# A change to a kernel

A Trainium2 kernel in Tile. Each change is traced through the code before it is run; then its result is given, and at the end why.

## The inputs

From the reference program:

~~~python
D_MODEL = 2048
BATCH = 1
SEQ = 512
DEPTH = 1
GRID_W = 64
MIX_DIM = D_MODEL
CONV_DIM = MIX_DIM // 2
NA_HEADS = 16
NA_HEAD_DIM = 64
NA_DIM = NA_HEADS * NA_HEAD_DIM
CONV_K = 31
WIN_H = 8
WIN_W = 16
IN_COLS = 2 * CONV_DIM + 3 * NA_DIM
D_FF = 5632
FFN_K = 3
EPS = 1e-6
kernel_name = "hybrid_conformer_conv_natten_convffn"
_drawn_inputs = setup_inputs
def setup_inputs(seed: int = 0) -> dict:
    key = jax.random.key(seed)
    ks = jax.random.split(key, 18)
    L = DEPTH
    def nrm(k, shape, scale):
        return jax.random.normal(k, shape, jnp.float32) * scale
    return {
        "x": nrm(ks[0], (BATCH, SEQ, D_MODEL), 1.0),
        "attn_norm_g": 1.0 + nrm(ks[1], (L, D_MODEL), 0.02),
        "w_in": nrm(ks[2], (L, D_MODEL, IN_COLS), D_MODEL ** -0.5),
        "conv_dw_w": nrm(ks[3], (L, CONV_K, CONV_DIM), CONV_K ** -0.5),
        "conv_dw_b": nrm(ks[4], (L, CONV_DIM), 0.02),
        "conv_ln_g": 1.0 + nrm(ks[5], (L, CONV_DIM), 0.02),
        "conv_ln_b": nrm(ks[6], (L, CONV_DIM), 0.02),
        "rpb": nrm(ks[7], (L, NA_HEADS, 2 * WIN_H - 1, 2 * WIN_W - 1), 0.1),
        "conv_out_g": 1.0 + nrm(ks[8], (L, CONV_DIM), 0.02),
        "na_out_g": 1.0 + nrm(ks[9], (L, NA_DIM), 0.02),
        "w_out": nrm(ks[10], (L, MIX_DIM, D_MODEL), MIX_DIM ** -0.5),
        "ffn_norm_g": 1.0 + nrm(ks[11], (L, D_MODEL), 0.02),
        "w_up": nrm(ks[12], (L, D_MODEL, 2 * D_FF), D_MODEL ** -0.5),
        "ffn_dw_w": nrm(ks[13], (L, FFN_K, 2 * D_FF), FFN_K ** -0.5),
        "ffn_dw_b": nrm(ks[14], (L, 2 * D_FF), 0.02),
        "w_down": nrm(ks[15], (L, D_FF, D_MODEL), D_FF ** -0.5),
        "final_norm_g": 1.0 + nrm(ks[16], (D_MODEL,), 0.02),
    }
def setup_inputs(seed=0):
    import zlib
    import numpy as np
    out = dict(_drawn_inputs(seed))
    spreads = {}
    factors = {'conv_dw_b': 2.711,
     'conv_ln_g': 4.234,
     'conv_ln_b': 4.912,
     'conv_out_g': 5.575,
     'na_out_g': 5.259,
     'ffn_norm_g': 5.03,
     'ffn_dw_b': 5.051,
     'final_norm_g': 2.902}
    for name, (base, spread) in spreads.items():
        noise = np.random.default_rng([zlib.crc32(name.encode()), seed]).standard_normal(out[name].shape)
        drawn = base * np.exp(spread * noise) if base else spread * noise
        out[name] = __import__('jax').numpy.asarray(drawn.astype(out[name].dtype))
    for name, factor in factors.items():
        out[name] = (out[name] * factor).astype(out[name].dtype)
    return out
~~~

## The kernel

This version passes the check below.

~~~python
from contextlib import ExitStack, contextmanager
import numpy as np
import concourse.bass as bass
import concourse.tile as tile
from concourse import mybir
from concourse.masks import make_identity
from concourse._compat import with_exitstack
F32 = mybir.dt.float32
F32R = mybir.dt.float32r
AF = mybir.ActivationFunctionType
ALU = mybir.AluOpType
AX = mybir.AxisListType
P = 128
D = 2048
S = 512
GW = 64
CONV = 1024
HEADS = 16
DH = 64
NA = 1024
CK = 31
WH = 8
WW = 16
FF = 5632
EPS = 1e-6
KD = D // P
NC_ = CONV // P
NP_ = HEADS // 2
NF = FF // P
U = 8
PAD = CK // 2
KW = 32
BLK = 16
NB = GW // BLK
KC0 = [0, 8, 24, 32]
H = S // 2
CH = 4
NCH = NF // CH
NT = 79
NR = 9
NEG = -1.0e30
ORDER = "aaaqqaqaaaqqaqqq"
NORM_AT = 5
PCOLS = [("g1", KD), ("dww", NC_ * CK), ("dwb", NC_), ("lng", NC_), ("lnb", NC_), ("cog", NC_),
         ("nag", NC_), ("g2", KD), ("fww", 2 * NF * 3), ("fwb", 2 * NF), ("g3", KD)]
POFF = {}
_o = 0
for _n, _w in PCOLS:
    POFF[_n] = _o
    _o += _w
NPAR = _o
@with_exitstack
def layer(ctx: ExitStack, tc: tile.TileContext, xT, w_in, w_out, w_up, w_down, par, tab, out):
    nc = tc.nc
    consts = ctx.enter_context(tc.tile_pool(name="consts", bufs=1))
    wpool = ctx.enter_context(tc.tile_pool(name="w", bufs=3))
    tp = ctx.enter_context(tc.tile_pool(name="t", bufs=NT))
    sm = ctx.enter_context(tc.tile_pool(name="sm", bufs=2))
    dram = ctx.enter_context(tc.tile_pool(name="dram", bufs=1, space=bass.MemoryType.DRAM))
    psm = ctx.enter_context(tc.tile_pool(name="psm", bufs=3, space=bass.MemoryType.PSUM))
    psa = ctx.enter_context(tc.tile_pool(name="psa", bufs=1, space=bass.MemoryType.PSUM))
    @contextmanager
    def shifted(by):
        at = tc.cur_priority
        tc.cur_priority = max(at + by, 0)
        yield
        tc.cur_priority = at + (tc.cur_priority - max(at + by, 0))
    def t2(name, dt=F32):
        return tp.tile([P, S], dt, tag="t2k", name=name)
    def t4(shape, name):
        return wpool.tile(shape, F32, tag="raw", name=name, bufs=NR)
    prm = consts.tile([P, NPAR], F32, name="prm")
    nc.sync.dma_start(prm, par)
    def pc(name, i):
        o = POFF[name] + i
        return prm[:, o:o + 1]
    ones = consts.tile([P, P], F32, name="ones")
    nc.vector.memset(ones, 1.0)
    ident = consts.tile([P, P], F32, name="ident")
    make_identity(nc, ident)
    def raw_unit(src, n):
        raw = t4([P, U * P], "raw")
        return raw, nc.sync.dma_start(raw[:, :n], src)
    def parts(raw, n):
        hi = wpool.tile([P, U * P], F32R, tag="whi", name="whi")
        lo = wpool.tile([P, U * P], F32R, tag="wlo", name="wlo")
        i = nc.scalar.activation(hi[:, :n], raw[:, :n], AF.Copy)
        j = nc.vector.tensor_sub(lo[:, :n], raw[:, :n], hi[:, :n].bitcast(F32))
        return hi, lo, i, j
    def unit(src, n):
        return parts(raw_unit(src, n)[0], n)[:2]
    def mm3(ps, w, wk, mh, ml, start, stop):
        hi, lo = w[:2]
        a = slice(wk * P, (wk + 1) * P)
        nc.tensor.matmul(ps, hi[:, a], mh, start=start, stop=False)
        nc.tensor.matmul(ps, hi[:, a], ml, start=False, stop=False)
        return nc.tensor.matmul(ps, lo[:, a], mh, start=False, stop=stop)
    steps = []
    def tick(behind):
        while steps:
            try:
                with tc.issue_after(behind.ins):
                    next(steps[0])
                return
            except StopIteration:
                steps.pop(0)
    def split(src, g, name):
        h, l = t2(name + "h", F32R), t2(name + "l", F32R)
        nc.scalar.activation(h, src, AF.Copy, scale=g)
        nc.vector.scalar_tensor_tensor(l, src, g, h.bitcast(F32), op0=ALU.mult, op1=ALU.subtract)
        return h, l
    def sum_sq(acc, src, first, to=slice(0, S)):
        if first:
            nc.scalar.activation(acc, src, AF.Square)
        else:
            q = t2("sq")[:, to]
            nc.scalar.activation(q, src, AF.Square)
            nc.vector.tensor_add(acc, acc, q)
    def rsqrt_steps(acc, n, name, to=slice(0, S), keep=True):
        m = (to.stop - to.start) // P
        ps = psa.tile([P, 2, S], F32, tag="sc", name="st")[:, 0]
        for i in range(m):
            nc.tensor.matmul(ps[:, i:i + 1], acc[:, to.start + i * P:to.start + (i + 1) * P], ones[:, 0:1],
                             start=True, stop=True)
        v, r, y = (sm.tile([P, S // P], F32, tag="rs" + c, name="rs" + c)[:, :m] for c in "vry")
        nc.vector.tensor_scalar(v, ps[:, :m], 1.0 / n, EPS, op0=ALU.mult, op1=ALU.add)
        nc.scalar.activation(r, v, AF.Sqrt)
        nc.vector.reciprocal(r, r)
        nc.vector.tensor_mul(y, v, r)
        nc.vector.tensor_mul(y, y, r)
        nc.vector.tensor_scalar(y, y, -0.5, 1.5, op0=ALU.mult, op1=ALU.add)
        nc.vector.tensor_mul(y, y, r)
        dg = t2("dg")
        for i in range(m):
            nc.vector.tensor_scalar(dg[:, i * P:(i + 1) * P], ident, y[:, i:i + 1], None, op0=ALU.mult)
        yield
        ps = psa.tile([P, 2, S], F32, tag="sc", name="st")[:, 0]
        nc.tensor.matmul(ps[:, :m * P], ones, dg[:, :m * P], start=True, stop=True)
        if not keep:
            return ps[:, :m * P]
        res = t2(name)
        nc.scalar.activation(res[:, to], ps[:, :m * P], AF.Copy)
        return res
    def rsqrt_of(*a, **k):
        g = rsqrt_steps(*a, **k)
        while True:
            try:
                next(g)
            except StopIteration as e:
                return e.value
    xs, x1, early = [], [], []
    acc1 = t2("acc1")
    pin = tc.keep_in_program_order
    first = [w_in[n, :, u * U * P:(u + 1) * U * P] for u in range(KD // U) for n in (NC_, 0)]
    for k in range(KD):
        x1.append(t2("x"))
        last = pin(nc.sync.dma_start(x1[k], xT[k]))
        h, l = t2("xh", F32R), t2("xl", F32R)
        pin(nc.scalar.activation(h, x1[k], AF.Copy, scale=pc("g1", k)))
        pin(nc.vector.scalar_tensor_tensor(l, x1[k], pc("g1", k), h.bitcast(F32), op0=ALU.mult, op1=ALU.subtract))
        xs.append((h, l))
        if k in (0, 2, 6, 15):
            raw, i = raw_unit(first[len(early)], U * P)
            pin(i)
            w = parts(raw, U * P)
            pin(w[2])
            pin(w[3])
            early.append(w[:2])
    early = [early[0], early[2], early[1], early[3]]
    rstd, late = [], []
    def stats1():
        for k in range(KD):
            sum_sq(acc1, x1[k], k == 0)
        for _ in range(3):
            yield
        rstd.append((yield from rsqrt_steps(acc1, D, "rstd1")))
    steps.append(stats1())
    def project(n):
        ps = psm.tile([P, S], F32, tag="mm", name="pj")
        for u in range(KD // U):
            w = early.pop(0) if early else unit(w_in[n, :, u * U * P:(u + 1) * U * P], U * P)
            for k in range(U):
                kk = u * U + k
                m = mm3(ps, w, k, xs[kk][0], xs[kk][1], kk == 0, kk == KD - 1)
            tick(m)
            while late:
                late.pop()()
        return ps
    ys, ypair = [], []
    def glu(i):
        pg, pv = project(NC_ + i), project(i)
        late.append(lambda: gated(i, pg, pv))
    def gated(i, pg, pv):
        g = t2("gate")
        nc.vector.tensor_mul(g, pg, rstd[0])
        nc.scalar.activation(g, g, AF.Sigmoid)
        nc.vector.tensor_mul(g, g, rstd[0])
        h = t2("ch")
        nc.vector.tensor_mul(h, pv, g)
        with shifted(600):
            if i % 2 == 0:
                ypair.append(t4([P, 2, S], "y"))
            y = ypair[-1][:, i % 2]
            o = POFF["dww"] + i * CK
            nc.vector.tensor_scalar(y, h, prm[:, o + PAD:o + PAD + 1], pc("dwb", i), op0=ALU.mult, op1=ALU.add)
            for j in range(CK):
                if j != PAD:
                    a, b = max(PAD - j, 0), S + min(PAD - j, 0)
                    nc.vector.scalar_tensor_tensor(y[:, a:b], h[:, a + j - PAD:b + j - PAD], prm[:, o + j:o + j + 1],
                                                   y[:, a:b], op0=ALU.mult, op1=ALU.add)
            ys.append(y)
    def group_a():
        acc = t2("acc")
        nc.vector.tensor_add(acc, ys[0], ys[1])
        for i in range(2, NC_):
            nc.vector.tensor_add(acc, acc, ys[i])
        ps = psa.tile([P, 2, S], F32, tag="sc", name="st")[:, 0]
        nc.tensor.matmul(ps, ones, acc, start=True, stop=True)
        mu = t2("mu")
        nc.vector.tensor_scalar(mu, ps, 1.0 / CONV, None, op0=ALU.mult)
        acc = t2("acc")
        for i in range(NC_):
            nc.vector.tensor_sub(ys[i], ys[i], mu)
            sum_sq(acc, ys[i], i == 0)
        r = rsqrt_of(acc, CONV, "rln")
        acc = t2("acc")
        for i in range(NC_):
            nc.vector.tensor_mul(ys[i], ys[i], r)
            nc.scalar.activation(ys[i], ys[i], AF.Silu, scale=pc("lng", i), bias=pc("lnb", i))
            sum_sq(acc, ys[i], i == 0)
        r = rsqrt_of(acc, CONV, "ra")
        for i in range(NC_):
            nc.vector.tensor_mul(ys[i], ys[i], r)
    aos = []
    acc_na = t2("accna")
    def grid(t, c0, w):
        return t.rearrange("p (r c) -> p r c", c=GW)[:, :, c0:c0 + w]
    def qkv(p):
        got = []
        for j, nm in enumerate("qkv"):
            ps = project(2 * NC_ + j * NP_ + p)
            if nm == "q":
                t = t2(nm)
                by = "p (r b c) -> p r b c"
                nc.vector.tensor_mul(t.rearrange("p (b r c) -> p r b c", b=NB, r=WH),
                                     ps.rearrange(by, b=NB, r=WH), rstd[0].rearrange(by, b=NB, r=WH))
            elif nm == "k":
                t = t2(nm)
                nc.vector.tensor_mul(t, ps, rstd[0])
            else:
                t = [t2("vw").rearrange("p (b k) -> p b k", b=2) for _ in range(NB // 2)]
                for b in range(NB):
                    nc.vector.tensor_mul(t[b // 2][:, b % 2].rearrange("p (r c) -> p r c", c=KW), grid(ps, KC0[b], KW),
                                         grid(rstd[0], KC0[b], KW))
            got.append(t)
        return got
    def attend(p, q, k, v):
        hps = [slice(j * DH, (j + 1) * DH) for j in range(2)]
        vt = []
        for half in range(2):
            ps = psa.tile([P, 4, P], F32, tag="tr", name="trv", bufs=2)
            for c in range(4):
                nc.tensor.transpose(ps[:, c, :], v[half][:, c // 2, c % 2 * P:(c % 2 + 1) * P], ident)
            t = t2("vt").rearrange("p (c k) -> p c k", c=4)
            nc.scalar.activation(t, ps, AF.Copy)
            vt.append(t)
        po = psa.tile([P, S], F32, tag="po", name="po")
        soft = []
        def scores(b0):
            both = psa.tile([P, 2, 2, 2 * P], F32, tag="sc", name="sc")
            for i in range(2):
                b = b0 + i
                for j, hp in enumerate(hps):
                    m = nc.tensor.matmul(both[:, j, i, :], q[hp, b * P:(b + 1) * P], grid(k, KC0[b], KW)[hp],
                                         start=True, stop=True)
                    if i or j:
                        pin(m)
            for j in range(2):
                tb = t2("tab").rearrange("p (i k) -> p i k", i=2)
                i = nc.sync.dma_start(tb, tab[2 * p + j][:, b0 // 2:b0 // 2 + 2])
                if p == 0:
                    pin(i)
                s = t2("s").rearrange("p (i k) -> p i k", i=2)
                nc.vector.scalar_tensor_tensor(s, both[:, j], DH ** -0.5, tb, op0=ALU.mult, op1=ALU.add)
                nm = sm.tile([P, 2], F32, tag="nm", name="nm")
                nc.vector.tensor_reduce(nm, s, axis=AX.X, op=ALU.max, negate=True)
                su = sm.tile([P, 2], F32, tag="su", name="su")
                for i in range(2):
                    nc.scalar.activation(s[:, i], s[:, i], AF.Exp, bias=nm[:, i:i + 1], accum_out=su[:, i:i + 1])
                nc.vector.reciprocal(su, su)
                for i in range(2):
                    nc.scalar.activation(s[:, i], s[:, i], AF.Copy, scale=su[:, i:i + 1])
                soft.append(s)
        pts = []
        def turn():
            pts.clear()
            for j in range(2):
                s = soft.pop(0)
                ps = psa.tile([P, 4, P], F32, tag="tr", name="trp", bufs=2)
                for i in range(2):
                    for ch in range(2):
                        m = nc.tensor.transpose(ps[:, 2 * i + ch, :], s[:, i, ch * P:(ch + 1) * P], ident)
                        if i or j or ch:
                            pin(m)
                pt = t2("pt").rearrange("p (c k) -> p c k", c=4)
                nc.scalar.activation(pt, ps, AF.Copy)
                pts.append(pt)
        def values(b0):
            for i in range(2):
                b = b0 + i
                for ch in range(2):
                    for j in (1, 0):
                        hp = hps[j]
                        m = nc.tensor.matmul(grid(po, b * BLK, BLK)[hp], vt[b // 2][:, 2 * (b % 2) + ch, hp],
                                             pts[j][:, 2 * i + ch, :], start=(ch == 0), stop=(ch == 1))
                        if (i, ch, j) != (0, 0, 1):
                            pin(m)
        yield
        scores(0)
        yield
        yield
        scores(2)
        turn()
        yield
        values(0)
        yield
        turn()
        yield
        values(2)
        ao = t2("ao")
        nc.scalar.activation(ao, po, AF.Copy)
        aos.append(ao)
        sum_sq(acc_na, ao, p == 0)
        yield
    p, n = -1, 0
    for step in ORDER:
        if step == "a":
            if n < 2:
                with tc.issue_after(last.ins):
                    glu(n)
            else:
                glu(n)
            n += 1
            continue
        p += 1
        steps.append(attend(p, *qkv(p)))
        if p == NORM_AT:
            with shifted(50):
                group_a()
    x2 = []
    for d in range(KD):
        xk = t2("x2")
        nc.sync.dma_start(xk, xT[d])
        x2.append(xk)
    def out_half(half, m, after=None):
        for d in range(KD):
            w = unit(w_out[half, d], U * P)
            ps = psm.tile([P, S], F32, tag="mm", name="po2")
            for k in range(U):
                i = mm3(ps, w, k, m[k][0], m[k][1], k == 0, k == U - 1)
            nc.vector.tensor_add(x2[d], x2[d], ps)
            tick(i)
            if after:
                after(d)
    ma = [split(ys[i], pc("cog", i), "ma") for i in range(NC_)]
    mb = []
    def norm_b():
        r = yield from rsqrt_steps(acc_na, NA, "rna")
        for i in range(NP_):
            nc.vector.tensor_mul(aos[i], aos[i], r)
            mb.append(split(aos[i], pc("nag", i), "mb"))
    steps.append(norm_b())
    out_half(0, ma)
    assert not steps
    acc2 = t2("acc2")
    xd = [dram.tile([P, S], F32, name=f"x2d{d}") for d in range(KD)]
    comb = [[] for _ in range(7)]
    def halves(src, c):
        t = t2("xc", F32R)
        nc.scalar.activation(t[:, :H], src, AF.Copy)
        nc.vector.tensor_sub(t[:, H:], src, t[:, :H].bitcast(F32))
        comb[c].append((t[:, :H], t[:, H:]))
    def after(d):
        nc.sync.dma_start(xd[d], x2[d])
        sum_sq(acc2, x2[d], d == 0)
        if d % 2 == 0:
            return
        b = []
        for i in (d - 1, d):
            t = t2("b")
            nc.scalar.activation(t, x2[i], AF.Copy, scale=pc("g2", i))
            b += [t[:, :H], t[:, H:]]
        b11, b12, b21, b22 = b
        t = t2("t")
        t1, t2_ = t[:, :H], t[:, H:]
        nc.vector.tensor_sub(t1, b11, b12)
        nc.vector.scalar_tensor_tensor(t2_, b22, -1.0, t1, op0=ALU.mult, op1=ALU.subtract)
        t = t2("t")
        t3, t4_ = t[:, :H], t[:, H:]
        nc.vector.tensor_sub(t3, b22, b12)
        nc.vector.scalar_tensor_tensor(t4_, t2_, -1.0, b21, op0=ALU.mult, op1=ALU.subtract)
        for c, f in enumerate((b11, t1, t2_, b21, t3, b22, t4_)):
            halves(f, c)
    out_half(1, mb, after)
    rstd2 = []
    def stats2():
        rstd2.append((yield from rsqrt_steps(acc2, D, "rstd2")))
    steps.append(stats2())
    def up(f):
        a11, a21, a22, a12 = (raw_unit(w_up[f, q], U * P)[0] for q in range(4))
        def product(c, w):
            w = parts(w, U * P)
            ps = (psa.tile([P, S], F32, tag="po", name="pu") if c == 6 else
                  psm.tile([P, S], F32, tag="mm", name="pu"))[:, :H]
            for k in range(U):
                m = mm3(ps, w, k, *comb[c][k], k == 0, k == U - 1)
            tick(m)
            return ps
        add = nc.vector.tensor_add
        uu, vv = t2("u"), t2("v")
        u, t, u2 = uu[:, :H], uu[:, H:], vv[:, :H]
        g, v = t2("g"), t2("vl")
        nc.scalar.activation(u, product(0, a11), AF.Copy)
        s_ = t4([P, U * P], "ws")
        add(s_, a21, a22)
        nc.scalar.activation(t, product(1, s_), AF.Copy)
        add(s_, s_, a11)
        add(u2, u, product(2, s_))
        add(t, t, u2)
        add(g[:, :H], u, product(3, a12))
        add(a21, a21, a11)
        ps = product(4, a21)
        add(u2, u2, ps)
        add(v[:, H:], t, ps)
        add(s_, s_, a12)
        add(g[:, H:], t, product(5, s_))
        add(v[:, :H], u2, product(6, a22))
        return g, v
    def conv3(a, n):
        y = t2("uy")
        o = POFF["fww"] + 3 * n
        nc.scalar.activation(y, a, AF.Identity, scale=prm[:, o + 1:o + 2], bias=pc("fwb", n))
        nc.vector.scalar_tensor_tensor(y[:, 1:], a[:, :S - 1], prm[:, o:o + 1], y[:, 1:], op0=ALU.mult, op1=ALU.add)
        nc.vector.scalar_tensor_tensor(y[:, :S - 1], a[:, 1:], prm[:, o + 2:o + 3], y[:, :S - 1],
                                       op0=ALU.mult, op1=ALU.add)
        return y
    def hidden(f):
        g, v = up(f)
        nc.vector.tensor_mul(g, g, rstd2[0])
        nc.vector.scalar_tensor_tensor(v, v, -1.0, rstd2[0], op0=ALU.mult, op1=ALU.mult)
        g, v = conv3(g, f), conv3(v, NF + f)
        nc.scalar.activation(g, g, AF.Silu)
        nc.vector.tensor_mul(g, g, v)
        return g
    def in_two(g):
        h, l = t2("hh", F32R), t2("hl", F32R)
        nc.scalar.activation(h, g, AF.Copy)
        nc.vector.tensor_sub(l, g, h.bitcast(F32))
        return h, l
    def down(f0, hs, ds):
        n = len(hs)
        for d0 in range(ds.start, ds.stop, U // n):
            w = unit(w_down[:, (f0 * KD + d0 * n) * P:(f0 * KD + d0 * n + U) * P], U * P)
            for d in range(d0, d0 + U // n):
                ps = psa.tile([P, S], F32, tag="tr", name="pd", bufs=2)
                for k in range(n):
                    mm3(ps, w, (d - d0) * n + k, *hs[k], k == 0, k == n - 1)
                t = t2("pdc")
                nc.scalar.activation(t, ps, AF.Copy)
                nc.gpsimd.dma_start(xd[d], t, accum_op=ALU.add)
    pend = None
    for c in range(NCH):
        hs = []
        for i in range(CH):
            hs.append(hidden(c * CH + i))
            at = [0, 4, 8, 12, 16] if c < NCH - 1 else [0, 0, 4, 8, 16]
            if pend is not None:
                down(*pend, slice(at[i], at[i + 1]))
        pend = (c * CH, [in_two(h) for h in hs])
    f0, hs = pend
    n = CH
    x2 = []
    for d in range(KD):
        xk = t2("x2")
        nc.sync.dma_start(xk, xd[d])
        x2.append(xk)
    ws = []
    for d0 in range(0, KD, 2):
        raw, _ = raw_unit(w_down[:, (f0 * KD + d0 * n) * P:(f0 * KD + (d0 + 2) * n) * P], 2 * n * P)
        for i in range(2):
            h, l = t2("dh", F32R), t2("dl", F32R)
            o = slice(i * n * P, (i + 1) * n * P)
            nc.scalar.activation(h, raw[:, o], AF.Copy)
            nc.vector.tensor_sub(l, raw[:, o], h.bitcast(F32))
            ws.append((h, l))
    def finish(d, r, to):
        nc.vector.scalar_tensor_tensor(x2[d][:, to], x2[d][:, to], pc("g3", d), r, op0=ALU.mult, op1=ALU.mult)
        nc.sync.dma_start(out[d, :, to], x2[d][:, to])
    done = None
    for t0 in range(0, S, S // 2):
        to = slice(t0, t0 + S // 2)
        acc3 = t2("acc3")
        for d in range(KD):
            ps = psm.tile([P, S], F32, tag="mm", name="pd")[:, to]
            for k in range(n):
                mm3(ps, ws[d], k, hs[k][0][:, to], hs[k][1][:, to], k == 0, k == n - 1)
            nc.vector.tensor_add(x2[d][:, to], x2[d][:, to], ps)
            sum_sq(acc3[:, to], x2[d][:, to], d == 0, to=to)
            if done is not None:
                finish(d, *done)
        done = (rsqrt_of(acc3, D, "rstd3", to=to, keep=False), to)
    for d in range(KD):
        finish(d, *done)
def _cols(a):
    return np.asarray(a).reshape(-1, P).T
def _units(w):
    k, n = w.shape
    return w.reshape(k // P, P, n // P, P).transpose(2, 1, 0, 3).reshape(n // P, P, k)
def kernel(**inputs):
    import concourse.bacc as bacc
    from concourse.bass_utils import run_bass_kernel_spmd
    a = {n: np.asarray(v) for n, v in inputs.items()}
    xT = np.ascontiguousarray(a["x"][0].T).reshape(KD, P, S)
    w_in = np.ascontiguousarray(_units(a["w_in"][0]))
    wo = a["w_out"][0]
    w_out = np.stack([_units(wo[:CONV]), _units(wo[CONV:])])
    w_up = _units(a["w_up"][0])
    wd = a["w_down"][0]
    w_down = np.concatenate([_units(wd[f * P:(f + CH) * P]).transpose(1, 0, 2).reshape(P, -1)
                             for f in range(0, NF, CH)], axis=1)
    wu = w_up.reshape(2, NF, P, KD // 2, 2, P).transpose(1, 0, 4, 2, 3, 5).reshape(NF, 4, P, U * P)
    w_up = np.ascontiguousarray(wu[:, [0, 2, 3, 1]])
    par = np.concatenate([
        _cols(a["attn_norm_g"][0]),
        a["conv_dw_w"][0].T.reshape(NC_, P, CK).transpose(1, 0, 2).reshape(P, -1),
        _cols(a["conv_dw_b"][0]), _cols(a["conv_ln_g"][0]), _cols(a["conv_ln_b"][0]),
        _cols(a["conv_out_g"][0]), _cols(a["na_out_g"][0]), _cols(a["ffn_norm_g"][0]),
        a["ffn_dw_w"][0].T.reshape(2 * NF, P, 3).transpose(1, 0, 2).reshape(P, -1),
        _cols(a["ffn_dw_b"][0]), _cols(a["final_norm_g"])], axis=1)
    rpb = a["rpb"][0]
    qr, qc = np.divmod(np.arange(P), BLK)
    kr, kc = np.divmod(np.arange(2 * P), KW)
    tab = np.full((HEADS, 3, P, 2 * P), NEG, rpb.dtype)
    for kind, b in ((0, 0), (1, 1), (2, 3)):
        c = b * BLK + qc[:, None]
        k = KC0[b] + kc[None, :]
        start = np.clip(c - WW // 2, 0, GW - WW)
        q_, k_ = np.nonzero((k >= start) & (k < start + WW))
        tab[:, kind, q_, k_] = rpb[:, kr[k_] - qr[q_] + WH - 1, (k - c)[q_, k_] + WW - 1]
    tab = np.ascontiguousarray(tab.transpose(0, 2, 1, 3))
    arrays = {"xT": xT, "w_in": w_in, "w_out": w_out, "w_up": w_up, "w_down": w_down,
              "par": np.ascontiguousarray(par), "tab": tab}
    nc = bacc.Bacc("TRN2", target_bir_lowering=False, num_devices=1, dynamic_dma_scratch_size=1024)
    args = [nc.dram_tensor(f"in_{n}", v.shape, mybir.dt.from_np(v.dtype), kind="ExternalInput").ap()
            for n, v in arrays.items()]
    out = nc.dram_tensor("out_T", (KD, P, S), F32, kind="ExternalOutput").ap()
    with tile.TileContext(nc) as tc:
        layer(tc, *args, out)
    r = run_bass_kernel_spmd(nc, [{f"in_{n}": v for n, v in arrays.items()}], core_ids=[0])
    return np.asarray(r.results[0]["out_T"]).reshape(D, S).T[None]
~~~

## The check

Each version is built for the chip and then run in the instruction-level simulator with its race detector on. The run must end, and the outputs must be finite and agree with the reference within bounds. A version can fail by a data race, a semaphore race, a deadlock, NaN or inf, wrong values, a read of memory that it has not written, or a refusal by the build. The simulator fills memory that was never written with NaN and refuses most reads of bytes that still belong to an earlier tile. Tile gives a tile its slot at its first write; tiles of one tag take their slots in the order in which the code first writes them, while other ready work may be reordered; a deadlock over slots is found when the kernel is built. The race detector takes semaphore waits and drains, with what follows from them, as order. Queue order serves between TensorE's matmuls and transposes, except in the row-tile case below; on another engine it does not order a compute instruction's write after an earlier compute instruction's read, whatever the distance. It also counts as data races, when nothing orders them, two engines on one PSUM bank and 32-partition quadrant, reads included; two matmuls from different row tiles of one tiling mode into one bank and quadrant; and two Pool instructions in which different Q7 cores both read or both write the same 16 partitions, the cores being counted from each operand's start partition. A wait on an engine's compute instruction covers its earlier compute instructions. Most reads of SBUF or PSUM bytes last written under another tensor's name are refused, padding included.

## Change 1, to the kernel above

~~~diff
--- before.py
+++ after.py
@@ -38,9 +38,11 @@
 NCH = NF // CH
 NT = 79
 NR = 9
+AHEAD = 1
 NEG = -1.0e30
 ORDER = "aaaqqaqaaaqqaqqq"
-NORM_AT = 5
+NORM_AT = 6
+RA_AFTER = 5
 PCOLS = [("g1", KD), ("dww", NC_ * CK), ("dwb", NC_), ("lng", NC_), ("lnb", NC_), ("cog", NC_),
          ("nag", NC_), ("g2", KD), ("fww", 2 * NF * 3), ("fwb", 2 * NF), ("g3", KD)]
 POFF = {}
@@ -95,15 +97,24 @@
         nc.tensor.matmul(ps, hi[:, a], mh, start=start, stop=False)
         nc.tensor.matmul(ps, hi[:, a], ml, start=False, stop=False)
         return nc.tensor.matmul(ps, lo[:, a], mh, start=False, stop=stop)
-    steps = []
+    steps, asteps = [], []
     def tick(behind):
-        while steps:
-            try:
-                with tc.issue_after(behind.ins):
-                    next(steps[0])
-                return
-            except StopIteration:
-                steps.pop(0)
+        for todo in (steps, asteps):
+            while todo:
+                try:
+                    with tc.issue_after(behind.ins):
+                        next(todo[0])
+                    break
+                except StopIteration:
+                    todo.pop(0)
+    plan, made = [], []
+    def weights():
+        at = weights.at
+        weights.at += 1
+        while len(made) < min(at + 1 + AHEAD, len(plan)):
+            made.append(plan[len(made)]())
+        return made[at]
+    weights.at = 0
     def split(src, g, name):
         h, l = t2(name + "h", F32R), t2(name + "l", F32R)
         nc.scalar.activation(h, src, AF.Copy, scale=g)
@@ -166,7 +177,18 @@
             pin(w[2])
             pin(w[3])
             early.append(w[:2])
-    early = [early[0], early[2], early[1], early[3]]
+    for i in (0, 2, 1, 3):
+        plan.append(lambda i=i: early[i])
+    a_, q_ = iter(range(NC_)), iter(range(NP_))
+    for step in ORDER:
+        i = next(a_ if step == "a" else q_)
+        for n in ((NC_ + i, i) if step == "a" else (2 * NC_ + j * NP_ + i for j in range(3))):
+            for u in range(KD // U):
+                plan.append(lambda n=n, u=u: unit(w_in[n, :, u * U * P:(u + 1) * U * P], U * P))
+    del plan[4:8]
+    for half in range(2):
+        for d in range(KD):
+            plan.append(lambda half=half, d=d: unit(w_out[half, d], U * P))
     rstd, late = [], []
     def stats1():
         for k in range(KD):
@@ -178,7 +200,7 @@
     def project(n):
         ps = psm.tile([P, S], F32, tag="mm", name="pj")
         for u in range(KD // U):
-            w = early.pop(0) if early else unit(w_in[n, :, u * U * P:(u + 1) * U * P], U * P)
+            w = weights()
             for k in range(U):
                 kk = u * U + k
                 m = mm3(ps, w, k, xs[kk][0], xs[kk][1], kk == 0, kk == KD - 1)
@@ -209,11 +231,13 @@
                     nc.vector.scalar_tensor_tensor(y[:, a:b], h[:, a + j - PAD:b + j - PAD], prm[:, o + j:o + j + 1],
                                                    y[:, a:b], op0=ALU.mult, op1=ALU.add)
             ys.append(y)
+    ma, ra = [], []
     def group_a():
         acc = t2("acc")
         nc.vector.tensor_add(acc, ys[0], ys[1])
         for i in range(2, NC_):
             nc.vector.tensor_add(acc, acc, ys[i])
+        yield
         ps = psa.tile([P, 2, S], F32, tag="sc", name="st")[:, 0]
         nc.tensor.matmul(ps, ones, acc, start=True, stop=True)
         mu = t2("mu")
@@ -222,15 +246,19 @@
         for i in range(NC_):
             nc.vector.tensor_sub(ys[i], ys[i], mu)
             sum_sq(acc, ys[i], i == 0)
-        r = rsqrt_of(acc, CONV, "rln")
+        yield
+        yield
+        r = yield from rsqrt_steps(acc, CONV, "rln")
         acc = t2("acc")
         for i in range(NC_):
             nc.vector.tensor_mul(ys[i], ys[i], r)
             nc.scalar.activation(ys[i], ys[i], AF.Silu, scale=pc("lng", i), bias=pc("lnb", i))
+            ma.append(split(ys[i], pc("cog", i), "ma"))
+        for i in range(NC_):
             sum_sq(acc, ys[i], i == 0)
-        r = rsqrt_of(acc, CONV, "ra")
-        for i in range(NC_):
-            nc.vector.tensor_mul(ys[i], ys[i], r)
+        for _ in range(RA_AFTER):
+            yield
+        ra.append((yield from rsqrt_steps(acc, CONV, "ra")))
     aos = []
     acc_na = t2("accna")
     def grid(t, c0, w):
@@ -345,33 +373,37 @@
         p += 1
         steps.append(attend(p, *qkv(p)))
         if p == NORM_AT:
-            with shifted(50):
-                group_a()
+            asteps.append(group_a())
     x2 = []
     for d in range(KD):
         xk = t2("x2")
         nc.sync.dma_start(xk, xT[d])
         x2.append(xk)
-    def out_half(half, m, after=None):
+    def out_half(m, read):
         for d in range(KD):
-            w = unit(w_out[half, d], U * P)
+            w = weights()
             ps = psm.tile([P, S], F32, tag="mm", name="po2")
             for k in range(U):
                 i = mm3(ps, w, k, m[k][0], m[k][1], k == 0, k == U - 1)
-            nc.vector.tensor_add(x2[d], x2[d], ps)
             tick(i)
-            if after:
-                after(d)
-    ma = [split(ys[i], pc("cog", i), "ma") for i in range(NC_)]
-    mb = []
+            read(d, ps)
+    mb, wait = [], []
     def norm_b():
         r = yield from rsqrt_steps(acc_na, NA, "rna")
         for i in range(NP_):
             nc.vector.tensor_mul(aos[i], aos[i], r)
             mb.append(split(aos[i], pc("nag", i), "mb"))
+    def read_a(d, ps):
+        wait.append((d, ps))
+        while ra and wait:
+            d, ps = wait.pop(0)
+            t = t2("oa")
+            nc.vector.tensor_mul(t, ps, ra[0])
+            nc.vector.tensor_add(x2[d], x2[d], t)
     steps.append(norm_b())
-    out_half(0, ma)
-    assert not steps
+    assert len(ma) == NC_
+    out_half(ma, read_a)
+    assert not steps and not asteps and not wait
     acc2 = t2("acc2")
     xd = [dram.tile([P, S], F32, name=f"x2d{d}") for d in range(KD)]
     comb = [[] for _ in range(7)]
@@ -380,7 +412,8 @@
         nc.scalar.activation(t[:, :H], src, AF.Copy)
         nc.vector.tensor_sub(t[:, H:], src, t[:, :H].bitcast(F32))
         comb[c].append((t[:, :H], t[:, H:]))
-    def after(d):
+    def after(d, ps):
+        nc.vector.tensor_add(x2[d], x2[d], ps)
         nc.sync.dma_start(xd[d], x2[d])
         sum_sq(acc2, x2[d], d == 0)
         if d % 2 == 0:
@@ -401,40 +434,60 @@
         nc.vector.scalar_tensor_tensor(t4_, t2_, -1.0, b21, op0=ALU.mult, op1=ALU.subtract)
         for c, f in enumerate((b11, t1, t2_, b21, t3, b22, t4_)):
             halves(f, c)
-    out_half(1, mb, after)
     rstd2 = []
     def stats2():
         rstd2.append((yield from rsqrt_steps(acc2, D, "rstd2")))
+    def factors(f):
+        def make(c):
+            if c == 0:
+                a[:] = [raw_unit(w_up[f, q], U * P)[0] for q in range(4)] + [t4([P, U * P], "ws")]
+            a11, a21, a22, a12, s_ = a
+            if c == 1:
+                add(s_, a21, a22)
+            elif c == 2:
+                add(s_, s_, a11)
+            elif c == 4:
+                add(a21, a21, a11)
+            elif c == 5:
+                add(s_, s_, a12)
+            return parts((a11, s_, s_, a12, a21, s_, a22)[c], U * P)[:2]
+        a = []
+        return [lambda c=c: make(c) for c in range(7)]
+    add = nc.vector.tensor_add
+    def down_units(c, i):
+        at = [0, 4, 8, 12, 16] if c < NCH - 1 else [0, 0, 4, 8, 16]
+        return range(at[i], at[i + 1], U // CH) if c else ()
+    def down_weights(f0, d0):
+        return w_down[:, (f0 * KD + d0 * CH) * P:(f0 * KD + d0 * CH + U) * P]
+    for c in range(NCH):
+        for i in range(CH):
+            plan.extend(factors(c * CH + i))
+            for d0 in down_units(c, i):
+                plan.append(lambda c=c, d0=d0: unit(down_weights((c - 1) * CH, d0), U * P))
+    out_half(mb, after)
     steps.append(stats2())
     def up(f):
-        a11, a21, a22, a12 = (raw_unit(w_up[f, q], U * P)[0] for q in range(4))
-        def product(c, w):
-            w = parts(w, U * P)
+        def product(c):
+            w = weights()
             ps = (psa.tile([P, S], F32, tag="po", name="pu") if c == 6 else
                   psm.tile([P, S], F32, tag="mm", name="pu"))[:, :H]
             for k in range(U):
                 m = mm3(ps, w, k, *comb[c][k], k == 0, k == U - 1)
             tick(m)
             return ps
-        add = nc.vector.tensor_add
         uu, vv = t2("u"), t2("v")
         u, t, u2 = uu[:, :H], uu[:, H:], vv[:, :H]
         g, v = t2("g"), t2("vl")
-        nc.scalar.activation(u, product(0, a11), AF.Copy)
-        s_ = t4([P, U * P], "ws")
-        add(s_, a21, a22)
-        nc.scalar.activation(t, product(1, s_), AF.Copy)
-        add(s_, s_, a11)
-        add(u2, u, product(2, s_))
+        nc.scalar.activation(u, product(0), AF.Copy)
+        nc.scalar.activation(t, product(1), AF.Copy)
+        add(u2, u, product(2))
         add(t, t, u2)
-        add(g[:, :H], u, product(3, a12))
-        add(a21, a21, a11)
-        ps = product(4, a21)
+        add(g[:, :H], u, product(3))
+        ps = product(4)
         add(u2, u2, ps)
         add(v[:, H:], t, ps)
-        add(s_, s_, a12)
-        add(g[:, H:], t, product(5, s_))
-        add(v[:, :H], u2, product(6, a22))
+        add(g[:, H:], t, product(5))
+        add(v[:, :H], u2, product(6))
         return g, v
     def conv3(a, n):
         y = t2("uy")
@@ -457,14 +510,13 @@
         nc.scalar.activation(h, g, AF.Copy)
         nc.vector.tensor_sub(l, g, h.bitcast(F32))
         return h, l
-    def down(f0, hs, ds):
-        n = len(hs)
-        for d0 in range(ds.start, ds.stop, U // n):
-            w = unit(w_down[:, (f0 * KD + d0 * n) * P:(f0 * KD + d0 * n + U) * P], U * P)
-            for d in range(d0, d0 + U // n):
+    def down(hs, ds):
+        for d0 in ds:
+            w = weights()
+            for d in range(d0, d0 + U // CH):
                 ps = psa.tile([P, S], F32, tag="tr", name="pd", bufs=2)
-                for k in range(n):
-                    mm3(ps, w, (d - d0) * n + k, *hs[k], k == 0, k == n - 1)
+                for k in range(CH):
+                    mm3(ps, w, (d - d0) * CH + k, *hs[k], k == 0, k == CH - 1)
                 t = t2("pdc")
                 nc.scalar.activation(t, ps, AF.Copy)
                 nc.gpsimd.dma_start(xd[d], t, accum_op=ALU.add)
@@ -473,11 +525,11 @@
         hs = []
         for i in range(CH):
             hs.append(hidden(c * CH + i))
-            at = [0, 4, 8, 12, 16] if c < NCH - 1 else [0, 0, 4, 8, 16]
-            if pend is not None:
-                down(*pend, slice(at[i], at[i + 1]))
-        pend = (c * CH, [in_two(h) for h in hs])
-    f0, hs = pend
+            if c == NCH - 1 and i == CH - 1:
+                hs = [in_two(h) for h in hs]
+            down(pend, down_units(c, i))
+        pend = hs if c == NCH - 1 else [in_two(h) for h in hs]
+    hs = pend
     n = CH
     x2 = []
     for d in range(KD):
@@ -486,7 +538,7 @@
         x2.append(xk)
     ws = []
     for d0 in range(0, KD, 2):
-        raw, _ = raw_unit(w_down[:, (f0 * KD + d0 * n) * P:(f0 * KD + (d0 + 2) * n) * P], 2 * n * P)
+        raw, _ = raw_unit(down_weights(NF - CH, d0), U * P)
         for i in range(2):
             h, l = t2("dh", F32R), t2("dl", F32R)
             o = slice(i * n * P, (i + 1) * n * P)
~~~

### Trace

**Step 1. The hunks in order.**
- Constants: `AHEAD = 1`, `NORM_AT = 6`, `RA_AFTER = 5`.
- `tick`: advances `steps` and `asteps` once each, under `tc.issue_after(behind.ins)`; `weights()` makes units one ahead (tags `raw`, `whi`, `wlo`).
- `plan`: four early units, the `w_in` units in `ORDER`, `del plan[4:8]`, 32 `w_out` units.
- `project`: takes `weights()`.
- `group_a`: now a generator; PSUM tag `sc`; fills `ma` before scaling and keeps the scale as `ra`.
- Main loop and `out_half`: `group_a` queued at p = 6; `read_a` holds `mm` tiles until `ra` exists; new tile `oa`.
- `after`: takes over the `x2 += ps` add.
- `factors`, `down_units`, `down_weights`: FFN weight work moves into `plan`; `ws` declared at c = 0.
- `up`, `down`: take `weights()`; tags `mm`, `po`, `tr`.
- FFN loop: the last chunk's `in_two` moves before its last `down`.
- Tail: the last `w_down` slice goes through `down_weights`.

**Step 2. Does `plan` match the order of use?** The first "a" needs (n=8,u=0), (8,1), (0,0), (0,1). `first` is (8,0), (0,0), (8,1), (0,1), so indices 0, 2, 1, 3 give that order. Entries 4 to 7 are the same four units from the `ORDER` loop and are deleted. A "q" step plans `2*NC_ + j*NP_ + i`, the argument that `qkv` passes to `project`. The count is 4 + 28 + 48 = 80 units, then `w_out` half 0 and half 1. The sequences coincide.

**Step 3. Does looking ahead exhaust `whi`/`wlo` (3 slots)?** Calls at = 0, 1, 2 return early units and allocate nothing. At at = 3, unit 4 is written while `early[3]` is in use; the slots of `early[0]`, `early[2]` and `early[1]` belong to matmuls traced earlier. In steady state unit at and unit at+1 are live, two of three slots.

**Step 4. Tick count.** `project` ticks twice, so "a" costs 4 ticks and "q" 6. With `ORDER = "aaaqqaqaaaqqaqqq"`, `attend(p)` is appended after ticks 18, 24, 34, 52, 58, 68, 74, 80. `attend` has 7 yields and runs at ticks 19–25, 26–32, 35–41, 53–59, 60–66, 69–75, 76–82, 83–89. `norm_b` yields at 90 and ends at 91. `out_half(ma, read_a)` supplies ticks 81 to 96, tick 81 + d for tile d, so `steps` is empty at the assert and `mb` is full.

**Step 5. `group_a` by tick.** It is appended after tick 74, since `qkv(6)` is evaluated before `asteps.append`. The last `gated` ran after tick 63, so `ys` has 8 entries. The `break` leaves only the `while`, so `asteps` advances on every tick.
- 75: sum of `ys`, first `yield`.
- 76: mean matmul, `mu`, squares, second `yield`.
- 77: third `yield`.
- 78: first part of `rsqrt_steps` for `rln`.
- 79: `rln` done, Silu, `ma` filled, `sum_sq`, yield 1 of `RA_AFTER`.
- 80, 81, 82, 83: yields 2, 3, 4, 5.
- 84 (d = 3): first part of `rsqrt_steps(acc, CONV, "ra")`, four column matmuls.
- 85 (d = 4): `nc.tensor.matmul(ps[:, :m * P], ones, dg...)`, copy, `ra.append`.

`assert len(ma) == NC_` holds after tick 79. At d = 4 `read_a` drains `wait`, so the second assert holds as well. Tracing gets past both.

**Step 6. How many `mm` tiles are held?** `psm` has `bufs=3`, and PSUM is full: `mm` 3 banks, `sc` 2, `tr` 2, `po` 1. In `read_a`, `while ra and wait` does nothing for d = 0, 1, 2, 3. The only reader of each held tile is `nc.vector.tensor_mul(t, ps, ra[0])`. The tiles of d = 0, 1, 2 take the three slots once the projections of `qkv(7)` are read. None is released before `ra[0]` is written.

**Step 7. Can `ra[0]` be made without a fourth slot?** The tile of d = 3 gets its slot at its first write, `nc.tensor.matmul(ps, hi[:, a], mh, start=start, stop=False)` with k = 0. It needs the release of a held tile, hence the `tensor_mul` above, hence `nc.scalar.activation(res[:, to], ps[:, :m * P], AF.Copy)` for `ra`. That copy reads the broadcast matmul of tick 85, which reads `dg`, which comes from the column matmuls of tick 84. Tick 84 is `tick(i)` with `i` the last matmul of d = 3, and its block is traced `with tc.issue_after(behind.ins)`. That adds an edge from each TensorE instruction of the block to `i`. The column matmuls are TensorE instructions, so they may not be moved ahead of `i`. The instruction `i` accumulates into the same tile as the first matmul of d = 3 and depends on it.

The cycle: first matmul of d = 3 → free `mm` slot → `tensor_mul(t, ps, ra[0])` for d = 0 → `ra` copy → `ra` matmuls → last matmul of d = 3 → first matmul of d = 3. Tick 85 closes a second one through d = 4, which would need a fifth slot. Every link is a data dependency, a slot wait or an explicit edge, so reordering of ready work cannot break it.

**Step 8. Values of the deferred scale.** `ra` is one factor per token, spread over all partitions by the `ones` matmul. Scaling `ps` column by column after the contraction equals scaling `ys` before it. `sum_sq` reads the same post-Silu `ys`. `tensor_mul(t, ps, ra[0])` has one PSUM input and one SBUF input on VectorE, which is legal; `oa` is fully written before the add reads it.

**Step 9. Tag `sc`, one slot, now shared with `attend` inside a tick.** `both` is read within `scores`; the mean tile is read by `mu` in tick 76; in `rsqrt_steps` the first tile is read into `v` before the `yield`, the second by the copy. No `sc` tile is held over a tick.

**Step 10. `factors`.** `a` and `add` are bound before `make` runs. `s_` is first written at c = 1 by `add(s_, a21, a22)`; c = 0 only names it. The operand list a11, s_, s_, a12, a21, s_, a22 and the adds at c = 1, 2, 4, 5 repeat the old `up`. `parts` reads `s_` at c = 1 before the add at c = 2 in trace order, a dependency Tile tracks on the tile. One f holds 5 `raw` slots; the next f's four loads are traced during product 6 or the last `down` unit, when at most `a22` or one unit is live, within 9.

**Step 11. `down` and the tail.** `down_units(0, i)` is empty, so `pend = None` is never indexed. For c = 10 the ranges are none, 0–4, 4–8, 8–16, in steps of 2, and the plan uses the same function. `down_weights(NF - CH, d0)` starts at (40·16 + 4·d0)·128 with width 8·128, equal to the old slice.

**Step 12. Tag `t2k`.** At tick 79 the 16 `ma` tiles join 32 `xs`, 6 `aos`, `rstd1`, `accna`, `acc`, `rln` and roughly 15 attention tiles, about 73 of 79. The peak depends on scheduling and cannot be formed exactly; a shortage would also be a wait over slots.

**Step 13. Weighing.** Indices, values and both asserts check out. The cycle of step 7 is certain on every schedule: three `mm` slots are held for `ra`, and `ra` is pinned behind the fourth tile's matmuls. Pressure on `t2k` is only possible and of the same kind. The forecast is a deadlock over the `mm` slots, found when the kernel is built, before any simulation.

Verdict before the run: it deadlocks (chance of passing: 4 in 100).

### Result

The version deadlocked.

~~~text
DeadlockException: Deadlock detected!
Tile po2_4214 (needed by I-4215, InstMatmult from kernel.py::97) is waiting for a slot of tag 'mm' of pool 'psm' (bufs=3); all of that tag's slots are held by po2_4079, po2_4124, po2_4168.
Tile whi_4340 (needed by I-4342, InstActivation from kernel.py::89) is waiting for a slot of tag 'whi' (without tag= or offset=, a tile's tag is its name) of pool 'w' (bufs=3); all of that tag's slots are held by whi_4164, whi_4210, whi_4290.
Tile raw_4786 (needed by I-4787, InstDMACopy from kernel.py::85) is waiting for a slot of tag 'raw' (without tag= or offset=, a tile's tag is its name) of pool 'w' (bufs=9); all of that tag's slots are held by raw_4338, raw_4415, raw_4457, raw_4505, raw_4552, raw_4606, raw_4684, raw_4718, raw_4752.
If the tiles on a line above must be live at the same time, raise bufs= for their tag or give some of them another tag.
  line 609, in kernel: with tile.TileContext(nc) as tc:
~~~

## Trying a fix

Step 7 found this cycle: po2_4079, po2_4124 and po2_4168 are the tiles of d = 0, 1, 2, and po2_4214 is d = 3. `RA_AFTER = 5` sets it off; both parts of `ra` must be traced by tick 83, behind d = 2.

~~~diff
--- before.py
+++ after.py
@@ -43,5 +43,5 @@
 ORDER = "aaaqqaqaaaqqaqqq"
 NORM_AT = 6
-RA_AFTER = 5
+RA_AFTER = 3
 PCOLS = [("g1", KD), ("dww", NC_ * CK), ("dwb", NC_), ("lng", NC_), ("lnb", NC_), ("cog", NC_),
          ("nag", NC_), ("g2", KD), ("fww", 2 * NF * 3), ("fwb", 2 * NF), ("g3", KD)]
~~~

The yields now fall on ticks 79, 80 and 81, the column matmuls on 82 (d = 1) and the broadcast on 83 (d = 2). So `ra` needs only the three `mm` tiles that have slots, and `read_a` drains all three at d = 2. With 4, the broadcast would still follow d = 3. `dg` and `ra` take `t2k` slots two ticks earlier, which seems affordable; an FFN fault hidden behind this build error is the remaining risk. Chance of passing: 86 in 100.

The patched version passed the check.

The run bears out the forecast: with `RA_AFTER = 3` the version builds and passes, though it was not run on a chip. The patch cures the fault by making `ra` behind d = 2, and keeps the deferred scale, the lookahead and the queued `group_a`. It gives up two ticks of slack between the squares and the column matmuls. `NORM_AT = 5` is another place to mend, untested here.

## Why change 1 failed

The deciding rule comes from the code and the message: a tag cannot have more live tiles than `bufs`, and a tile keeps its slot until its last access, here its last reader, has run. Once tiles whose readers need a later value hold all the slots, that value has to be made without a further tile of the tag. The earlier kernel was protected by `nc.vector.tensor_add(x2[d], x2[d], ps)` traced directly after each tile's matmuls, with no later value in between.

On a chip. The build stops while the instructions are being ordered, so no program exists and nothing reaches a chip.

The trace in hindsight. Step 7 decided it, and the tick counts of steps 4 and 5, on which it rests, recount correctly.

Step 3 sets the slots of three early units beside `early[3]`, but the tag has three slots for the four early units, so `early[3]` sits in one that another early unit gave up. Its finding that two units are live in steady state does not rest on this.

Step 12's total of about 73 rested on a rough 15 attention tiles. The message lists no `t2k` wait, and the patched version passes with `NT = 79`, so no shortage of that tag stopped it.

To carry over. When a change defers the read of a tag's tiles until a later value exists, count how many tiles of that tag are held before the value is produced and compare with `bufs`. Check also whether a dependency or an `issue_after` edge places the value's producers behind an instruction that needs one slot more.
